# A change to a kernel

A Trainium2 kernel in Tile for eight cores. Each change is traced through the code before it is run; then its result is given, and at the end why.

## The inputs

From the reference program:

~~~python
D_MODEL = 2048
BATCH = 1
SEQ = 256
DEPTH = 1
MIX_WIDTH = D_MODEL
ATTN_WIDTH = MIX_WIDTH // 2
SSM_WIDTH = MIX_WIDTH - ATTN_WIDTH
HEAD_DIM = 64
N_Q_HEADS = ATTN_WIDTH // HEAD_DIM
KV_RATIO = 8
N_KV_HEADS = N_Q_HEADS // KV_RATIO
KV_DIM = N_KV_HEADS * HEAD_DIM
WINDOW = 128
SSM_GROUP = 16
N_SSM_GROUPS = SSM_WIDTH // SSM_GROUP
STATE = 64
IN_COLS = ATTN_WIDTH + 2 * KV_DIM + SSM_WIDTH
D_FF = ((8 * D_MODEL // 3 + 255) // 256) * 256
CONV_WIDTH = 3
EPS = 1e-6
NEG = -1e30
kernel_name = "hybrid_swa_s5_convffn_sandwich_adaln"
~~~

The reference program's inputs, by name, type and shape, before any split over the cores:

~~~text
x: bfloat16 [1, 256, 2048]
c: bfloat16 [1, 2048]
w_ada: bfloat16 [1, 2048, 12288]
b_ada: bfloat16 [1, 12288]
g_pre_mix: bfloat16 [1, 2048]
g_post_mix: bfloat16 [1, 2048]
w_in: bfloat16 [1, 2048, 2304]
attn_sinks: bfloat16 [1, 16]
lam_re: bfloat16 [1, 64, 64]
lam_im: bfloat16 [1, 64, 64]
log_step: bfloat16 [1, 64]
ssm_b_re: bfloat16 [1, 64, 64, 16]
ssm_b_im: bfloat16 [1, 64, 64, 16]
ssm_c_re: bfloat16 [1, 64, 16, 64]
ssm_c_im: bfloat16 [1, 64, 16, 64]
ssm_d: bfloat16 [1, 64, 16]
w_glu: bfloat16 [1, 1024, 1024]
g_attn_out: bfloat16 [1, 1024]
g_ssm_out: bfloat16 [1, 1024]
w_out: bfloat16 [1, 2048, 2048]
g_pre_ffn: bfloat16 [1, 2048]
g_post_ffn: bfloat16 [1, 2048]
w_up: bfloat16 [1, 2048, 11264]
conv_w: bfloat16 [1, 3, 11264]
conv_b: bfloat16 [1, 11264]
w_down: bfloat16 [1, 5632, 2048]
~~~

## The kernel

This version passes the check below. Parts that the changes do not touch are left out, as marked.

~~~python
import math
from concourse import mybir
import concourse.bass as bass
BF = mybir.dt.bfloat16
F32 = mybir.dt.float32
ALU = mybir.AluOpType
ACTF = mybir.ActivationFunctionType
AX = mybir.AxisListType
M8 = ("core_a", "core_b", "hbm")
EPS = 1e-6
MAGIC = 12582912.0
TWO_PI = 6.283185
def input_shard_spec():
    return {
        "attn_sinks": (None, M8),
        "lam_re": (None, M8, None),
        "lam_im": (None, M8, None),
        "log_step": (None, M8),
        "ssm_b_re": (None, M8, None, None),
        "ssm_b_im": (None, M8, None, None),
        "ssm_c_re": (None, M8, None, None),
        "ssm_c_im": (None, M8, None, None),
# ... lines 23 to 27 left out
def kernel(tc, ins, outs):
    nc = tc.nc
    V, A, G, T, SY = nc.vector, nc.scalar, nc.gpsimd, nc.tensor, nc.sync
    pid = SY.partition_id()
    pidv = V.partition_id()
    out = outs[0]
    def dep(inst, on):
        tc.add_manual_dep(
            inst.ins, on.ins.name,
            mybir.DependencyInfo(mybir.DependencyClass.Sync, mybir.DependencyReason.DATA),
            reason="load order",
        )
# ... lines 40 to 42 left out
    ):
        def bank(name, dt=F32, shape=None):
            shape = shape or [128, 512 if dt == F32 else 1024]
            return PS.tile(shape, dt, name=name, tag="b")
        am = P.tile([128, 8, 4], F32, name="am")
        ar = P.tile([128, 8, 6], F32, name="ar")
        ag = P.tile([128, 8, 2], F32, name="ag")
        zg = P.tile([128, 8, 256], BF, name="zg")
        qs = P.tile([128, 8, 4], F32, name="qs")
        rM = [P.tile([128, 8, 256], BF, name=f"rM{i}") for i in range(2)]
        hg = P.tile([128, 8, 2, 256], BF, name="hg")
        yg = [P.tile([p_, 8, 256], BF, name=f"yg{i}") for i, p_ in enumerate((128, 64, 64))]
# ... lines 55 to 58 left out
        ) as cc:
            sem = list(cc.sems)
            def gather(dst, src, i):
                cc.remote_dma_broadcast_einops(dst, src, remote_sem=sem[i], repeat="R p f -> S p R f")
                cc.wait_inc(sem[i], 16, acquire=[dst])
            def scatter(dst, src, i):
                cc.remote_dma_broadcast_einops(dst, src, remote_sem=sem[i], rearrange="R p S f -> S p R f")
                cc.wait_inc(sem[i], 16, acquire=[dst])
            with tc.sbuf_pool(name="early", bufs=1) as E:
                vecs = E.tile([128, 128], BF, name="vecs")
                lam = E.tile([8, 3, 64], BF, name="lam")
                wam = E.tile([128, 16, 512], BF, name="wam")
                x_sb = E.tile([128, 2, 2048], BF, name="x_sb")
                wu_ = E.tile([128, 16, 128], BF, name="wu_")
                wkv = E.tile([128, 16, 256], BF, name="wkv")
                wq = E.tile([128, 16, 128], BF, name="wq")
                hT = E.tile([128, 16, 256], BF, name="hT")
                wout = E.tile([128, 2, 2048], BF, name="wout")
                wglu = E.tile([128, 8, 128], BF, name="wglu")
                war = E.tile([128, 16, 768], BF, name="war")
                xo = E.tile([32, 2048], BF, name="xo")
                cvec = P.tile([88, 2, 64], BF, name="cvec")
                wgf = P.tile([128, 16, 256], BF, name="wgf")
                xr = ins["x"][0].rearrange("(n p) f -> p n f", p=128)
                SY.dma_start(x_sb[:, 0], xr[:, 0])
                A.dma_start(lam[:, 1], ins["lam_im"][0])
                SY.dma_start(lam[:, 0], ins["lam_re"][0])
                A.dma_start(lam[:, 2, 0:1], ins["log_step"][0].rearrange("(g o) -> g o", o=1))
                SY.dma_start(vecs[0:16], ins["c"][0].rearrange("(k p) -> k p", p=128))
                SY.dma_start(x_sb[:, 1], xr[:, 1])
                wadr = ins["w_ada"][0].rearrange("(k p) n -> p k n", p=128)
                for q in range(4):
                    SY.dma_start(wam[:, 4 * q:4 * q + 4], wadr[:, 4 * q:4 * q + 4, bass.ds(pid * 512, 512)])
                badav = E.tile([96, 128], BF, name="badav")
                SY.dma_start(badav[:], ins["b_ada"][0].rearrange("(k p) -> k p", p=128))
                SY.dma_start(vecs[16:32], ins["g_pre_mix"][0].rearrange("(k p) -> k p", p=128))
                dvec = E.tile([128, 1], BF, name="dvec")
                vec2 = E.tile([128, 128], BF, name="vec2")
                sinkb = E.tile([128, 2], BF, name="sinkb")
                win = ins["w_in"][0].rearrange("(k p) n -> p k n", p=128)
                wu_ld = []
                for q in range(4):
                    wu_ld.append(SY.dma_start(wu_[:, 4 * q:4 * q + 4], win[:, 4 * q:4 * q + 4, bass.ds(pid * 128 + 1280, 128)]))
                ident = P.tile([128, 128], BF, name="ident")
                G.memset(ident[:], 1.0)
                G.affine_select(ident[:], ident[:], pattern=[[-1, 128]], compare_op=ALU.is_equal, fill=0.0, base=0, channel_multiplier=1)
                braw = E.tile([128, 2, 4, 16], BF, name="braw")
                G.dma_start(braw[:, 0], ins["ssm_b_re"][0].rearrange("(gp g2) p h -> (g2 p) gp h", g2=2))
                G.dma_start(braw[:, 1], ins["ssm_b_im"][0].rearrange("(gp g2) p h -> (g2 p) gp h", g2=2))
                NB = 64
                iot = E.tile([128, NB], mybir.dt.int32, name="iot")
                G.iota(iot[:], pattern=[[1, NB]], base=0, channel_multiplier=0)
                iotf = E.tile([128, NB], F32, name="iotf")
                G.tensor_copy(iotf[:], iot[:])
                craw = E.tile([128, 2, 2, 64], BF, name="craw")
                for i, nme in enumerate(("ssm_c_re", "ssm_c_im")):
                    G.dma_start(craw[:, i, 0], ins[nme][0].rearrange("g h p -> (g h) p"))
                sel = E.tile([128, 2, 64], BF, name="sel")
                mh = P.tile([128, 1], F32, name="mh")
                V.memset(mh[:], -0.5)
                wz = P.tile([128, 512], BF, name="wz")
                V.memset(wz[:], 0.0)
                epst = P.tile([128, 1], F32, name="epst")
                V.memset(epst[:], EPS)
                dum = P.tile([128, 2], F32, name="dum")
                V.memset(dum[:], 0.5)
                eb = E.tile([128, 2, 4, 4, 2, 16], BF, name="eb")
                V.memset(eb[:], 0.0)
                ce = E.tile([128, 2, 4, 2, 16], BF, name="ce")
                V.memset(ce[:], 0.0)
                for d in range(2):
                    V.tensor_copy(sel[:, d], ident[:, bass.ds((pidv // 4) * 64, 64)])
                identf = E.tile([8, 8], F32, name="identf")
                V.tensor_copy(identf[:], ident[0:8, 0:8])
                ca = E.tile([128, 2, 4, 4, 2, 16], BF, name="ca")
                V.memset(ca[:], 0.0)
                uz = E.tile([128, 4, 4, 64], BF, name="uz")
                V.memset(uz[:], 0.0)
                kt_sb = E.tile([128, 4, 128], BF, name="kt_sb")
                V.memset(kt_sb[:], 0.0)
                on2 = E.tile([128, 2], BF, name="on2")
# ... lines 140 to 142 left out
                on1 = E.tile([128, 1], BF, name="on1")
                V.memset(on1[:], 1.0 / 1024)
                mask = E.tile([128, 3, 128], BF, name="mask")
                V.memset(mask[:], 0.0)
                ones = E.tile([128, 128], BF, name="ones")
                V.memset(ones[:], 1.0)
                o2048 = P.tile([128, 128], BF, name="o2048")
                V.memset(o2048[:], 1.0 / 2048)
                def table(fn):
                    A.activation(dum[:, 1:2], dum[:, 0:1], fn)
                def warm(n):
                    wps_ = bank("warm")
                    for _ in range(n):
                        T.matmul(wps_[:], lhsT=ident[:], rhs=wz[:], start=True, stop=True)
                table(ACTF.Tanh)
                dt = E.tile([8, 1], F32, name="dt")
                A.activation(dt[:], lam[:, 2, 0:1], ACTF.Exp)
                lf = E.tile([8, 4, 2, 64], F32, name="lf")
# ... lines 161 to 168 left out
                lt = E.tile([128, 4, 4], F32, name="lt")
# ... lines 170 to 172 left out
                vps = bank("vps", BF)
                T.transpose(vps[:, 0:16], vecs[0:16, :], ident[0:16, 0:16])
                warm(6)
                cT = E.tile([128, 16], F32, name="cT")
                V.tensor_copy(cT[:], vps[:, 0:16])
                fr = E.tile([128, 4, 4], F32, name="fr")
# ... lines 179 to 183 left out
                NA = 20 + 4 * NB
                ang = E.tile([128, 2, NA], F32, name="ang")
                rnd = E.tile([128, 2, NA], F32, name="rnd")
                pw = E.tile([128, 4, 5], F32, name="pw")
                p4 = E.tile([128, 4], F32, name="p4")
                p4r = E.tile([128, 4], F32, name="p4r")
                ssq = E.tile([128, 2], F32, name="ssq")
                xrs = E.tile([128, 2], F32, name="xrs")
                mg = E.tile([128, 4, 5], F32, name="mg")
                cth = E.tile([128, 16], F32, name="cth")
                cact = P.tile([128, 16], BF, name="cact")
# ... lines 195 to 217 left out
                bl = E.tile([128, 2, 4, 16], F32, name="bl")
                blt = E.tile([128, 2, 2, 4, 16], F32, name="blt")
# ... lines 220 to 222 left out
                G.tensor_tensor(bl[:, 1], blt[:, 0, 1], blt[:, 1, 0], ALU.subtract)
                G.dma_start(dvec[:], ins["ssm_d"][0].rearrange("g (h o) -> (g h) o", o=1))
                G.dma_start(vec2[0:1], ins["g_attn_out"][:, :])
                G.dma_start(vec2[1:2], ins["g_ssm_out"][:, :])
                dec = E.tile([128, 2, 4, 64], F32, name="dec")
                for i in range(2):
                    G.tensor_copy(dec[:, i], mg[:, :, 4:5].broadcast_to([128, 4, 64]))
                G.memset(dec[:, :, :, 0:1], 0.0)
                xp = E.tile([128, 2, 4, 64], BF, name="xp")
                G.memset(xp[:, :, :, 0:1], 0.0)
                sc = E.tile([128, 2, NA], F32, name="sc")
                pam = bank("pam")
                def ada_mix(k0, k1):
                    for k in range(k0, k1):
                        for m in range(4):
                            T.matmul(pam[:, m:m + 1], lhsT=wam[:, k, 128 * m:128 * m + 128], rhs=cact[:, k:k + 1], start=(k == 0 and m == 0), stop=(k == 15), skip_group_check=True)
                def x_tr(n, q):
                    tp = bank("tp", BF, [128, 8, 128])
                    for k in range(8):
                        T.transpose(tp[:, k], x_sb[:, n, 128 * (8 * q + k):128 * (8 * q + k) + 128], ident[:])
                    dst = hT[:, 8 * q:8 * q + 8, 128 * n:128 * n + 128]
                    if (n, q) == (1, 0):
                        V.tensor_copy(dst, tp[:])
                    else:
                        A.copy(dst, tp[:])
                warm(1)
                x_tr(0, 0)
# ... lines 250 to 252 left out
                ak = E.tile([128, 2, 4, 5], F32, name="ak")
                V.tensor_tensor(ak[:, 0], mg[:], sc5[:, 1], ALU.mult)
                V.tensor_tensor(ak[:, 1], mg[:], sc5[:, 0], ALU.mult)
                gk = E.tile([128, 2, 4, 4], F32, name="gk")
                V.tensor_tensor(gk[:], ak[:, :, :, 1:5], ak[:, :, :, 0:4], ALU.subtract)
                tb = E.tile([128, 4, 4, 4, 16], F32, name="tb")
                S4 = [128, 4, 4, 16]
                def bk(ap):
                    return ap.rearrange("p g k -> p k g").unsqueeze(3).broadcast_to(S4)
                def bb(i):
                    return bl[:, i].unsqueeze(1).broadcast_to(S4)
# ... lines 264 to 274 left out
                s4 = E.tile([128, 4], F32, name="s4")
                A.copy(s4[:], pam[:, 0:4])
                gather(am[:], s4[:], 0)
                for d in range(2):
                    s = slice(64 * d, 64 * d + 64)
                    e = G if d else V
                    V.tensor_tensor(eb[s, 0, :, :, d], tb[s, 0], tb[s, 1], ALU.subtract)
                    e.tensor_tensor(eb[s, 1, :, :, d], tb[s, 2], tb[s, 3], ALU.add)
                dep(wu_ld[2], tb_i)
                A.copy(craw[:, :, 1], craw[:, :, 0])
                vps2 = bank("vps2", BF)
                T.transpose(vps2[:, 0:96], badav[:], ident[0:96, 0:96])
                T.transpose(vps2[:, 96:128], vecs[0:32, :], ident[0:32, 0:32])
                badaT = P.tile([128, 96], F32, name="badaT")
                gT = P.tile([128, 128], F32, name="gT")
                A.copy(badaT[:], vps2[:, 0:96])
                A.copy(gT[:, 0:32], vps2[:, 96:128])
                g_pre, g_post, g_pre2, g_post2 = (gT[:, 16 + 16 * i:32 + 16 * i] for i in range(4))
                for i in (0, 2):
# ... lines 294 to 297 left out
                for i in range(2):
                    T.transpose(cps[:, 128 * i:128 * i + 128], craw[:, i].rearrange("p d s -> p (d s)"), ident[:])
                warm(2)
                cst = E.tile([128, 2, 4, 16], BF, name="cst")
                for d in range(2):
                    s = slice(64 * d, 64 * d + 64)
                    src = cps[s, 0:256].rearrange("p (i gp g2 h) -> p i gp g2 h", i=2, gp=4, g2=2)[:, :, :, d]
                    A.copy(cst[s], src)
                    A.copy(ce[s, 0, :, d], src[:, 0])
                    A.mul(ce[s, 1, :, d], src[:, 1], -1.0)
                SY.dma_start(wkv[:], win[:, :, 1024:1280])
                SY.dma_start(wq[:], win[:, :, bass.ds(pid * 128, 128)])
                for i, nme in enumerate(("g_post_mix", "g_pre_ffn", "g_post_ffn")):
                    SY.dma_start(vec2[32 + 16 * i:48 + 16 * i], ins[nme][0].rearrange("(k p) -> k p", p=128))
                SY.dma_start(wglu[:], ins["w_glu"][0].rearrange("(k p) n -> p k n", p=128))
                SY.dma_start(sinkb[:], ins["attn_sinks"][0:1, :].broadcast_to([128, 2]))
                wo = ins["w_out"][0]
                SY.dma_start(wout[:, 0], wo[bass.ds(pid * 128, 128), :])
                war_ld = []
                def ld_war(q):
                    war_ld.append(SY.dma_start(war[:, q], wadr[:, q, bass.ds(pid * 768 + 4096, 768)]))
                for q in range(4):
                    ld_war(q)
                wout1_ld = SY.dma_start(wout[:, 1], wo[bass.ds(pid * 128 + 1024, 128), :])
                SY.dma_start(xo[:], ins["x"][0][bass.ds(pid * 32, 32), :])
                for q in range(4, 16):
                    ld_war(q)
                amv = E.tile([128, 32], F32, name="amv")
                V.tensor_tensor(amv[:], am[:].rearrange("p r f -> p (r f)"), badaT[:, 0:32], ALU.add)
                a1 = E.tile([128, 16], F32, name="a1")
                V.scalar_tensor_tensor(a1[:], amv[:, 16:32], 1.0, g_pre, ALU.add, ALU.mult)
                for k in range(16):
                    e = (0, 1, 0, 2, 0, 1, 0, 2, 0, 1, 0, 2, 0, 1, 0, 0)[k]
                    if e == 1:
                        A.activation(hT[:, k], hT[:, k], ACTF.Identity, bias=amv[:, k:k + 1], scale=a1[:, k:k + 1])
                    else:
                        (G if e else V).tensor_scalar(hT[:, k], hT[:, k], a1[:, k:k + 1], amv[:, k:k + 1], ALU.mult, ALU.add)
                wps = [bank(f"wps{i}", BF, [128, 4, 128]) for i in range(2)]
                wb = E.tile([128, 2, 4, 128], BF, name="wb")
                for i in range(2):
                    for k in range(4):
                        T.transpose(wps[i][:, k], eb[:, i, k].rearrange("p g d h -> p (g d h)"), ident[:])
                pu = bank("pu", F32, [128, 256])
                for k in range(16):
                    T.matmul(pu[:], lhsT=wu_[:, k], rhs=hT[:, k], start=(k == 0), stop=(k == 15))
                A.copy(wb[:, 0], wps[0][:])
                V.tensor_copy(wb[:, 1], wps[1][:])
                kt_ps = bank("kt_ps", F32, [128, 4, 128])
# ... lines 346 to 348 left out
                rc = E.tile([128, 256], BF, name="rc")
                G.tensor_copy(rc[:], sc[:, 1, 20:])
                tcx = E.tile([128, 4, 4, 4, 16], F32, name="tcx")
                def ba(i):
                    return ak[:, i, :, 1:5].rearrange("p g k -> p k g").unsqueeze(3).broadcast_to(S4)
                def bc(i):
                    return cst[:, i].unsqueeze(1).broadcast_to(S4)
# ... lines 356 to 359 left out
                for d in range(2):
                    s = slice(64 * d, 64 * d + 64)
                    G.tensor_tensor(ca[s, 0, :, :, d], tcx[s, 0], tcx[s, 1], ALU.subtract)
                    G.tensor_tensor(tcx[s, 3], tcx[s, 3], tcx[s, 2], ALU.add)
                    G.tensor_scalar(ca[s, 1, :, :, d], tcx[s, 3], -1.0, None, ALU.mult)
                u = E.tile([128, 4, 64], BF, name="u")
                A.copy(u[:], pu[:].rearrange("p (c j) -> p j c", j=4))
                for gp in range(4):
                    sl = slice(32 * gp, 32 * gp + 32)
                    (A.copy if gp == 3 else V.tensor_copy)(uz[sl, gp], u[sl])
                rs_ = E.tile([128, 2, 256], BF, name="rs_")
                A.copy(rs_[:, 0], sc[:, 0, 20:])
                A.mul(rs_[:, 1], sc[:, 0, 20:], -1.0)
                dvf = E.tile([128, 1], F32, name="dvf")
                V.tensor_copy(dvf[:], dvec[:])
                dgD = E.tile([128, 128], BF, name="dgD")
                V.tensor_scalar(dgD[:], ident[:], dvf[:, 0:1], None, ALU.mult)
                pw_ = [bank(f"pw{i}", F32, [128, 4, 64]) for i in range(2)]
                for i in range(2):
                    for j in range(4):
                        T.matmul(pw_[i][:], lhsT=wb[:, i, 3 - j], rhs=uz[:, :, j], start=(j == 0), stop=(j == 3))
                pwb = E.tile([128, 2, 256], BF, name="pwb")
                for i in range(2):
                    A.copy(pwb[:, i], pw_[i][:].rearrange("p g c -> p (g c)"))
                for gp in range(4):
                    sl = slice(32 * gp, 32 * gp + 32)
                    A.copy(kt_sb[sl, :, sl], kt_ps[sl, :, sl])
                table(ACTF.Gelu_apprx_tanh)
                pk = bank("pk", F32, [128, 256])
                for k in range(16):
                    T.matmul(pk[:], lhsT=wkv[:, k, 0:128], rhs=hT[:, k], start=(k == 0), stop=(k == 15))
                kb = E.tile([128, 256], BF, name="kb")
                A.copy(kb[:], pk[:])
                kT = E.tile([128, 256], BF, name="kT")
                pq = bank("pq", F32, [128, 256])
                for k in range(16):
                    T.matmul(pq[:], lhsT=wq[:, k], rhs=hT[:, k], start=(k == 0), stop=(k == 15))
                    if k == 7:
                        pk2 = bank("pk2", F32, [128, 256])
                        T.matmul(pk2[:], lhsT=sel[:].rearrange("p d c -> p (d c)"), rhs=kb[:], start=True, stop=True)
                        A.copy(kT[:], pk2[:])
                        vps3 = bank("vps3", BF)
                        T.transpose(vps3[:, 0:80], vec2[0:80, :], ident[0:80, 0:80])
                        A.copy(gT[:, 32:80], vps3[:, 32:80])
                        A.copy(gT[:, 80:82], vps3[:, 0:2])
                qT = E.tile([128, 256], BF, name="qT")
                A.mul(qT[:], pq[:], 0.125)
                t1 = E.tile([128, 2, 256], BF, name="t1")
                t2 = E.tile([128, 2, 256], BF, name="t2")
# ... lines 409 to 413 left out
                wr = E.tile([128, 512], BF, name="wr")
                V.tensor_tensor(wr[:], t1[:].rearrange("p i n -> p (i n)"), t2[:].rearrange("p i n -> p (i n)"), ALU.add)
                xs = E.tile([128, 2, 256], BF, name="xs")
                V.tensor_tensor_scan(xs[:].rearrange("p i n -> p (i n)"), dec[:].rearrange("p i g c -> p (i g c)"), wr[:], 0.0, ALU.mult, ALU.add)
                t3 = E.tile([128, 2, 4, 64], BF, name="t3")
                t4 = E.tile([128, 2, 4, 64], BF, name="t4")
# ... lines 420 to 428 left out
                for gp in range(4):
                    s = slice(32 * gp, 32 * gp + 32)
                    for j in range(4):
                        for i in range(2):
                            T.matmul(py[s, j], lhsT=ca[:, i, j, gp].rearrange("p d h -> p (d h)"), rhs=xp[:, i, gp], start=False, stop=(i == 1), skip_group_check=True, tile_position=(0, 32 * gp))
                z = E.tile([128, 256], BF, name="z")
# ... lines 435 to 438 left out
                sinkf = E.tile([128, 2], F32, name="sinkf")
                mx = E.tile([128, 2, 2], F32, name="mx")
                ngm = E.tile([128, 2, 2], F32, name="ngm")
                rsum = E.tile([128, 2, 2], F32, name="rsum")
                es = E.tile([128, 2, 2], F32, name="es")
                rinv = E.tile([128, 2, 2], F32, name="rinv")
                attn = E.tile([128, 256], BF, name="attn")
                pss = []
                for hh in range(2):
                    b = slice(64 * hh, 64 * hh + 64)
                    ps = bank(f"pss{hh}")
                    pss.append(ps)
                    T.matmul(ps[:, 0:384], lhsT=ident[:], rhs=mask[:].rearrange("p a b -> p (a b)"), start=True, stop=False, skip_group_check=True)
                    T.matmul(ps[:, 0:128], lhsT=qT[b, 0:128], rhs=kT[b, 0:128], start=False, stop=True, skip_group_check=True)
                    T.matmul(ps[:, 128:384], lhsT=qT[b, 128:256], rhs=kT[b, 0:256], start=False, stop=True, skip_group_check=True)
# ... lines 454 to 456 left out
                pr = E.tile([128, 2, 384], BF, name="pr")
                for hh in range(2):
# ... lines 459 to 461 left out
                    V.tensor_scalar(ngm[:, hh], mx[:, hh], -1.0, None, ALU.mult)
                    for n, (c0, c1) in enumerate(cuts):
                        A.activation(pr[:, hh, c0:c1], pss[hh][:, c0:c1], ACTF.Exp, bias=ngm[:, hh, n:n + 1], accum_out=rsum[:, hh, n:n + 1])
                V.tensor_tensor(es[:], sb2, mx[:], ALU.subtract)
                A.activation(es[:], es[:], ACTF.Exp)
                zh = E.tile([128, 256], BF, name="zh")
# ... lines 468 to 472 left out
                vv = E.tile([128, 2, 2, 64], BF, name="vv")
                for d in range(2):
                    V.tensor_copy(vv[:, :, d], pv[:, :, bass.ds((pidv // 4) * 64, 64)])
                pT = E.tile([128, 2, 3, 128], BF, name="pT")
                def p_tr(hh):
                    tp = bank("tpp", BF, [128, 3, 128])
                    for q in range(3):
                        T.transpose(tp[:, q], pr[:, hh, 128 * q:128 * q + 128], ident[:])
                    V.tensor_copy(pT[:, hh], tp[:])
                p_tr(0)
# ... lines 483 to 486 left out
                gth = E.tile([128, 256], BF, name="gth")
                A.activation(gth[:], pg[:], ACTF.Tanh, scale=0.5)
                rinv2 = E.tile([128, 2, 2], F32, name="rinv2")
# ... lines 490 to 492 left out
                dgr = E.tile([128, 2, 2, 64], F32, name="dgr")
                G.tensor_copy(dgr[:], rinv[:].rearrange("p h n -> p n h").unsqueeze(3).broadcast_to([128, 2, 2, 64]))
                ssm = E.tile([128, 256], BF, name="ssm")
                sqs = [E.tile([128, 256], BF, name=f"sq{i}") for i in range(2)]
                for hh in range(2):
                    b = slice(64 * hh, 64 * hh + 64)
                    po = bank("po", F32, [128, 256])
                    T.matmul(po[:, 0:128], lhsT=vv[:, 0].rearrange("p d c -> p (d c)"), rhs=pT[:, hh, 0], start=True, stop=True)
                    T.matmul(po[:, 128:256], lhsT=vv[:, 0].rearrange("p d c -> p (d c)"), rhs=pT[:, hh, 1], start=True, stop=False)
                    T.matmul(po[:, 128:256], lhsT=vv[:, 1].rearrange("p d c -> p (d c)"), rhs=pT[:, hh, 2], start=False, stop=True)
                    if hh:
                        A.copy(attn[b], po[b])
                    else:
                        V.tensor_copy(attn[b], po[b])
                V.scalar_tensor_tensor(ssm[:], gth[:], 1.0, zh[:], ALU.add, ALU.mult)
# ... lines 508 to 516 left out
                st = E.tile([128, 4], F32, name="stk")
                sth = E.tile([128, 2, 2], F32, name="sth")
# ... lines 519 to 526 left out
                def ada_rest(k0, k1):
                    for k in range(k0, k1):
                        for m in range(6):
                            T.matmul(par[:, m:m + 1], lhsT=war[:, k, 128 * m:128 * m + 128], rhs=cact[:, k:k + 1], start=(k == 0 and m == 0), stop=(k == 15), skip_group_check=True)
                xops = bank("xops", BF, [128, 16, 32])
                for kt in range(16):
                    T.transpose(xops[:, kt], xo[:, 128 * kt:128 * kt + 128], ident[0:32, 0:32])
                xoT = P.tile([128, 2, 256], BF, name="xoT")
                ada_rest(0, 2)
                warm(6)
                rr = E.tile([128, 4], F32, name="rr")
# ... lines 538 to 540 left out
                dg = E.tile([128, 4, 128], BF, name="dg")
# ... lines 542 to 546 left out
                for n in range(4):
                    T.matmul(pbs[n // 2][:, 128 * (n % 2):128 * (n % 2) + 128], lhsT=dg[:, n], rhs=ident[:], start=True, stop=True)
                def hv(ap, h):
                    return ap.rearrange("p (s h t) -> p s h t", h=2, t=16)[:, :, h]
                sas = [E.tile([128, 2, 128], BF, name=f"sa{i}") for i in range(2)]
                for h in range(2):
                    for i, act in enumerate(acts):
                        V.tensor_tensor(sas[i][:, h].rearrange("p (s t) -> p s t", t=16), hv(pbs[i][:], h), hv(act[:], h), ALU.mult)
                A.copy(xoT[:].rearrange("p h (k t) -> p k h t", t=16), xops[:].rearrange("p k (h t) -> p k h t", h=2))
                xsq = E.tile([128, 16, 32], BF, name="xsq")
                A.activation(xsq[:].rearrange("p k t -> p (k t)"), xops[:].rearrange("p k t -> p (k t)"), ACTF.Square)
                ssn, atn = sas
                mS = [E.tile([128, 8, 256], BF, name=f"mS{i}") for i in range(2)]
                groups = ((0, 4), (4, 8), (8, 12), (12, 14), (14, 16))
                def proj(h, gi):
                    k0, k1 = groups[gi]
                    pm = bank("pm", F32, [128, k1 - k0, 128])
                    for kt in range(k0, k1):
                        T.matmul(pm[:, kt - k0], lhsT=wout[:, 1, 128 * kt:128 * kt + 128], rhs=ssn[:, h], start=(kt == k0), stop=False, skip_group_check=True)
                        T.matmul(pm[:, kt - k0], lhsT=wout[:, 0, 128 * kt:128 * kt + 128], rhs=atn[:, h], start=False, stop=True, skip_group_check=True)
                    return pm
                def proj_out(h, gi, pm, e):
                    k0, k1 = groups[gi]
                    dv = mS[h][:].rearrange("p s (k t) -> p k s t", t=16)
                    src = pm[:].rearrange("p k (s t) -> p k s t", t=16)
                    return A.copy(dv[:, k0:k1], src) if e else V.tensor_copy(dv[:, k0:k1], src)
                for gi in range(5):
                    proj_out(0, gi, proj(0, gi), (0, 1, 0, 1, 1)[gi])
                scatter(rM[0][:], mS[0][:], 2)
                ada_rest(2, 16)
                s8 = E.tile([128, 6], F32, name="s8")
                s8_i = A.copy(s8[:], par[:, 0:6])
                gather(ar[:], s8[:], 4)
                pxq = bank("pxq")
                for kt in range(16):
                    T.matmul(pxq[:, 0:32], lhsT=o2048[:], rhs=xsq[:, kt], start=(kt == 0), stop=(kt == 15))
                sxq = P.tile([128, 32], F32, name="sxq")
                V.tensor_scalar(sxq[:], pxq[:, 0:32], EPS, None, ALU.add)
                def bt(t):
                    return t[:].unsqueeze(1).broadcast_to([128, 16, 16])
                def k3(ap):
                    return ap.rearrange("p (k t) -> p k t", t=16)
                a6 = P.tile([128, 48], F32, name="a6")
                V.tensor_tensor(a6[:].rearrange("p (r f) -> p r f", f=6), ar[:], badaT[:, 32:80].rearrange("p (r f) -> p r f", f=6), ALU.add)
                c1 = P.tile([128, 16, 16], BF, name="c1")
                c2 = P.tile([128, 16, 16], BF, name="c2")
                c3 = P.tile([128, 16, 16], BF, name="c3")
                c4 = P.tile([128, 2, 16, 8], BF, name="c4")
                def ex(ap):
                    return ap.unsqueeze(2).broadcast_to([128, 16, 16])
                cs = P.tile([128, 3, 16], F32, name="cs")
# ... lines 598 to 601 left out
                xc2 = P.tile([128, 2, 256], BF, name="xc2")
# ... lines 603 to 606 left out
                tts = [P.tile([128, 256], BF, name=f"tt{h}") for h in range(2)]
                s3s = [P.tile([128, 16, 3, 16], BF, name=f"s3{h}") for h in range(2)]
                tcs = [P.tile([128, 256], BF, name=f"tc2{h}") for h in range(2)]
                has = [P.tile([128, 256], BF, name=f"ha{h}") for h in range(2)]
                hos = [P.tile([128, 256], BF, name=f"ho{h}") for h in range(2)]
                rqs = [P.tile([128, 16], F32, name=f"rq{h}") for h in range(2)]
                n1s = [P.tile([128, 16], F32, name=f"n1{h}") for h in range(2)]
                n2s = [P.tile([128, 16], F32, name=f"n2{h}") for h in range(2)]
                r1s = [P.tile([128, 16], BF, name=f"r1{h}") for h in range(2)]
                r2s = [P.tile([128, 16], BF, name=f"r2{h}") for h in range(2)]
                psts = {}
                def mix_in(h):
                    tt, s3, tc2 = tts[h], s3s[h], tcs[h]
                    ps = bank("psm", F32, [128, 256])
                    for r in range(8):
                        T.matmul(ps[:], lhsT=ident[:], rhs=rM[h][:, r], start=(r == 0), stop=(r == 7))
                    V.tensor_tensor(tt[:], ps[:], c1f, ALU.mult)
                    A.activation(s3[:, :, 0], k3(ps[:]), ACTF.Square)
                    V.tensor_tensor(s3[:, :, 1], k3(tt[:]), k3(xoT[:, h]), ALU.mult)
                    V.tensor_tensor(s3[:, :, 2], k3(tt[:]), k3(tt[:]), ALU.mult)
                    V.tensor_tensor(tc2[:], tt[:], c2f, ALU.mult)
                def mix_st(h):
                    pst = psts[h] = bank("pst")
                    for kt in range(16):
                        T.matmul(pst[:, 0:48], lhsT=o2048[:], rhs=s3s[h][:, kt].rearrange("p a t -> p (a t)"), start=(kt == 0), stop=(kt == 15))
                def mix_r1(h):
                    A.activation(rqs[h][:], psts[h][:, 0:16], ACTF.Sqrt, bias=epst[:, 0:1])
                    with nc.allow_low_precision(reason="the scale multiplies bf16 values"):
                        V.reciprocal(r1s[h][:], rqs[h][:])
                def mix_r2(h):
                    pst, r1, n1, n2, ha = psts[h], r1s[h], n1s[h], n2s[h], has[h]
                    V.tensor_tensor(n1[:], pst[:, 32:48], r1[:], ALU.mult)
                    G.tensor_tensor(k3(ha[:]), k3(tcs[h][:]), bt(r1), ALU.mult)
                    V.scalar_tensor_tensor(n2[:], pst[:, 16:32], 2.0, n1[:], ALU.mult, ALU.add)
                    G.tensor_tensor(ha[:], ha[:], xc2[:, h], ALU.add)
                    V.tensor_tensor(n2[:], n2[:], r1[:], ALU.mult)
                    V.tensor_tensor(n2[:], n2[:], sxq[:, 16 * h:16 * h + 16], ALU.add)
                    V.tensor_scalar(n2[:], n2[:], EPS, None, ALU.max)
                    V.reciprocal(n2[:], n2[:])
                    A.activation(r2s[h][:], n2[:], ACTF.Sqrt)
                def mix_h(h):
                    V.tensor_tensor(k3(hos[h][:]), k3(has[h][:]), bt(r2s[h]), ALU.mult)
                    ho_i = V.tensor_tensor(hos[h][:], hos[h][:], c3f, ALU.add)
                    gather(hg[:, :, h], hos[h][:], (5, 8)[h])
                    return ho_i
                warm(1)
                mix_in(0)
                g0 = proj(1, 0)
                proj_out(1, 0, g0, 1)
                g1 = proj(1, 1)
                mix_st(0)
                proj_out(1, 1, g1, 0)
                mix_r1(0)
                g2 = proj(1, 2)
                g3 = proj(1, 3)
                g4 = proj(1, 4)
                proj_out(1, 2, g2, 1)
                proj_out(1, 3, g3, 1)
                proj_out(1, 4, g4, 1)
                mix_r2(0)
                scatter(rM[1][:], mS[1][:], 3)
                ho0_i = mix_h(0)
                warm(8)
                mix_in(1)
            with tc.sbuf_pool(name="late", bufs=1, reuse_waits="tile") as L:
                wur = ins["w_up"][0].rearrange("(k p) n -> p k n", p=128)
                wup, wup_ld = {}, {}
                cuts = ((1, 0, 320), (0, 0, 256), (1, 320, 704), (0, 256, 704))
                for i, (vg, e0, e1) in enumerate(cuts):
                    wup[i] = L.tile([128, 16, e1 - e0], BF, name=f"wup{i}")
                    for h in range(4):
                        k4 = slice(4 * h, 4 * h + 4)
                        wup_ld[i, h] = SY.dma_start(wup[i][:, k4], wur[:, k4, bass.ds(pid * 704 + 5632 * vg + e0, e1 - e0)])
                dep(wup_ld[0, 1], s8_i)
                dep(wup_ld[1, 1], ho0_i)
                def up_cols(m):
                    if m == 5:
                        return ((3, 640 - 256, 64), (0, 0, 64))
                    vg, c = (0, 128 * m) if m < 5 else (1, 128 * m - 704)
                    for i, (v, e0, e1) in enumerate(cuts):
                        if v == vg and e0 <= c and c + 128 <= e1:
                            return ((i, c - e0, 128),)
                cw, cb = ins["conv_w"][0], ins["conv_b"][0]
                for vg in range(2):
                    c0 = pid * 704 + 5632 * vg
                    SY.dma_start(cvec[44 * vg:44 * vg + 33, 0], cw[:, bass.ds(c0, 704)].rearrange("k (r p) -> k r p", p=64))
                    SY.dma_start(cvec[44 * vg + 33:44 * vg + 44, 0], cb[bass.ds(c0, 704)].rearrange("(r p) -> r p", p=64))
                wdn = L.tile([128, 6, 2048], BF, name="wdn")
                wdr = ins["w_down"][0]
                for q in (1, 2, 3, 4):
                    SY.dma_start(wdn[:, q], wdr[bass.ds(pid * 704 + 128 * q, 128), :])
                SY.dma_start(wgf[:], wadr[:, :, bass.ds(pid * 256 + 10240, 256)])
                SY.dma_start(wdn[0:64, 5], wdr[bass.ds(pid * 704 + 640, 64), :])
                SY.dma_start(wdn[:, 0], wdr[bass.ds(pid * 704, 128), :])
                ff = L.tile([128, 6, 256], BF, name="ff")
                V.memset(ff[64:128, 5], 0.0)
                cv = {}
                gl = {}
                pfs = {}
                def up_mm(m, h, ks=range(16)):
                    if m not in pfs:
                        pfs[m] = bank("pf", F32, [128, 8, 2, 16])
                    o = 0
                    for c_, c, w in up_cols(m):
                        for k in ks:
                            lhsT = wup[c_][:, k, c:c + w]
                            if h is None:
                                T.matmul(pfs[m][o:o + w], lhsT=lhsT, rhs=hg[:, :, :, 16 * k:16 * k + 16], start=(k == 0), stop=(k == 15), skip_group_check=True)
                            else:
                                T.matmul(pfs[m][o:o + w, :, h], lhsT=lhsT, rhs=hg[:, :, h, 16 * k:16 * k + 16], start=(k == 0 and h == 0), stop=(k == 15), skip_group_check=True)
                        o += w
                def up_conv(m, after):
                    ps = pfs[m][:].rearrange("p s h t -> p (s h t)")
                    t = L.tile([128, 256], BF, name=f"cv{m}")
                    A.activation(t[:], ps, ACTF.Identity, bias=cvT[:, 3, m:m + 1], scale=cvT[:, 2, m:m + 1])
                    for f, *args in after:
                        if f is gate_half:
                            f(*args)
                    V.scalar_tensor_tensor(t[:, 1:256], ps[:, 0:255], cvT[:, 1, m:m + 1], t[:, 1:256], ALU.mult, ALU.add)
                    V.scalar_tensor_tensor(t[:, 2:256], ps[:, 0:254], cvT[:, 0, m:m + 1], t[:, 2:256], ALU.mult, ALU.add)
                    cv[m] = t
                    for f, *args in after:
                        if f is prod:
                            f(*args)
                def up_tile(m, after=()):
                    if m in pfs:
                        if m > 7:
                            up_mm(m, 0, range(8, 16))
                        up_mm(m, 1)
                    else:
                        up_mm(m, None)
                    up_conv(m, after)
                def gate_half(i, lo):
                    m = 5 + i if not lo else 6 + i
                    src = slice(64, 128) if not lo else slice(0, 64)
                    dst = slice(0, 64) if not lo else slice(64, 128)
                    if i not in gl:
                        gl[i] = L.tile([128, 256], BF, name=f"gl{i}")
                    A.activation(gl[i][dst], cv[m][src], ACTF.Gelu_apprx_tanh)
                def prod(i):
                    n = 128 if i < 5 else 64
                    V.tensor_tensor(ff[0:n, i], gl[i][0:n], cv[i][0:n], ALU.mult)
                up_mm(6, 0, range(8))
                mix_st(1)
                mix_r1(1)
                mix_r2(1)
                ho1_i = mix_h(1)
                table(ACTF.Gelu_apprx_tanh)
                dep(wup_ld[2, 2], ho1_i)
                x1 = [L.tile([128, 2, 16, 8], BF, name=f"x1{h}") for h in range(2)]
                for h in range(2):
                    G.tensor_tensor(k3(tts[h][:]), k3(tts[h][:]), bt(r1s[h]), ALU.mult)
                    G.tensor_tensor(x1[h][:].rearrange("p b t a -> p a b t"), tts[h][:].rearrange("p (a b t) -> p a b t", b=2, t=16), xoT[:, h].rearrange("p (a b t) -> p a b t", b=2, t=16), ALU.add)
                G.tensor_copy(cvec[:, 1], cvec[:, 0])
                G.memset(wdn[64:128, 5], 0.0)
                blk = L.tile([128, 128], F32, name="blk")
                b3 = blk[:].rearrange("p (t a) -> p t a", a=8)
                G.memset(blk[:], 1.0)
                G.affine_select(b3, b3, pattern=[[-8, 16], [0, 8]], compare_op=ALU.is_ge, fill=0.0, base=0, channel_multiplier=1)
                G.affine_select(b3, b3, pattern=[[8, 16], [0, 8]], compare_op=ALU.is_ge, fill=0.0, base=7, channel_multiplier=-1)
                up_mm(6, 0, range(8, 16))
                up_mm(7, 0)
                for k0 in (0, 8):
                    for m in (0, 1):
                        up_mm(m, 0, range(k0, k0 + 8))
                for m in (8, 9, 10):
                    up_mm(m, 0, range(8))
                vps4 = bank("vps4", BF)
                T.transpose(vps4[:, 80:168], cvec[:].rearrange("r d p -> r (d p)"), ident[0:88, 0:88])
                cvT = P.tile([128, 4, 11], F32, name="cvT")
                for vg in range(2):
                    for d in range(2):
                        s = slice(64 * d, 64 * d + 64)
                        r0 = d if vg == 0 else 1 - d
                        m0, n = (11 * vg + r0) // 2, (11 - r0 + 1) // 2
                        A.copy(cvT[s, :, m0:m0 + n], vps4[s, 80 + 44 * vg:124 + 44 * vg].rearrange("p (q r) -> p q r", q=4)[:, :, r0:11:2])
                up_tile(6)
                g6 = ((gate_half, 0, True), (gate_half, 1, False))
                up_tile(7, g6)
                up_tile(0, ((gate_half, 1, True), (gate_half, 2, False)))
                up_tile(1)
                prod(1)
                up_tile(8)
                for m in (9, 10):
                    up_tile(m, ((gate_half, m - 7, True), (gate_half, m - 6, False)))
                up_tile(2, ((gate_half, 4, True), (gate_half, 5, False)))
                prod(2)
                for m in (3, 4):
                    up_tile(m)
                    prod(m)
                up_tile(5)
                gate_half(0, False)
                prod(0)
                prod(5)
                pieces = ((0, 16), (16, 24), (24, 32))
                sF = [L.tile([128, 8, 16 * (t1 - t0)], BF, name=f"sF{i}") for i, (t0, t1) in enumerate(pieces)]
                rF = (rM[0][:], rM[1][:, :, 0:128], rM[1][:, :, 128:256])
                pds = {}
                def down(i, b, a0, a1, ks, first, last, e):
                    t0, t1 = pieces[i]
                    n = t1 - t0
                    key = (i, b, a0)
                    if first:
                        pds[key] = bank("pd", F32, [128, a1 - a0, 8 * n])
                    ps = pds[key]
                    for a in range(a0, a1):
                        kt = 2 * a + b
                        for k in ks:
                            rhs = ff[:, k].rearrange("p (s t) -> p s t", t=32)[:, :, t0:t1]
                            T.matmul(ps[:, a - a0], lhsT=wdn[:, k, 128 * kt:128 * kt + 128], rhs=rhs, start=(first and a == a0 and k == ks[0]), stop=(last and k == ks[-1]), skip_group_check=True)
                    if last:
                        src = ps[:].rearrange("p a (s t) -> p a s t", t=n)
                        dst = sF[i][:].rearrange("p s (b t a) -> p b a s t", b=2, a=8)[:, b, a0:a1]
                        if e:
                            A.copy(dst, src)
                        else:
                            V.tensor_copy(dst, src)
                ov = out[0].rearrange("(r t) (a f) -> (t a) r f", t=32, a=8)
                tails = {}
                def tail_sum(i):
                    n = pieces[i][1] - pieces[i][0]
                    if i:
                        psf = bank("psf", F32, [128, 2, n, 8])
                        for r in range(8):
                            T.matmul(psf[:].rearrange("p b t a -> p (b t a)"), lhsT=ident[:], rhs=rF[i][:, r], start=(r == 0), stop=(r == 7))
                    else:
                        q4 = L.tile([128, 4, 256], BF, name="q4")
                        psf = L.tile([128, 2, n, 8], BF, name="q1")
# ... lines 835 to 837 left out
                    fsq = L.tile([128, 2, n, 8], BF, name=f"fsq{i}")
                    fc = L.tile([128, 2, n, 8], BF, name=f"fc{i}")
# ... lines 840 to 842 left out
                x1T = [L.tile([8 * (t1 - t0), 256], BF, name=f"x1T{i}") for i, (t0, t1) in enumerate(pieces)]
                def x1_tr(i, e):
                    t0, t1 = pieces[i]
                    n = t1 - t0
                    xps = bank("xps", BF, [8 * n, 2, 128])
                    for b in range(2):
                        T.transpose(xps[:, b], x1[t0 // 16][:, b, t0 % 16:t0 % 16 + n].rearrange("p t a -> p (t a)"), ident[:])
                    src = xps[:].rearrange("p b f -> p (b f)")
                    A.copy(x1T[i][:], src) if e else V.tensor_copy(x1T[i][:], src)
                ps3, ypss, srs, yos = {}, {}, {}, {}
                def tail_a(i):
                    n = pieces[i][1] - pieces[i][0]
                    fsq, fc = tails[i]
                    p3 = ps3[i] = bank("p3", F32, [8 * n, 2])
                    for b in range(2):
                        T.matmul(p3[:, 0:1], lhsT=fsq[:, b].rearrange("p t a -> p (t a)"), rhs=o2048[:, 0:1], start=(b == 0), stop=(b == 1), skip_group_check=True)
                    srs[i] = L.tile([8 * n, 1], F32, name=f"sr{i}")
                    V.tensor_copy(srs[i][:], p3[:, 0:1])
                def tail_t(i):
                    n = pieces[i][1] - pieces[i][0]
                    fc = tails[i][1]
                    yps = ypss[i] = bank("yps", BF, [8 * n, 2, 128])
                    for b in range(2):
                        T.transpose(yps[:, b], fc[:, b].rearrange("p t a -> p (t a)"), ident[:])
                def tail_b(i):
                    n = pieces[i][1] - pieces[i][0]
                    p3 = ps3[i]
                    T.matmul(p3[:, 1:2], lhsT=blk[0:8 * n, 0:8 * n], rhs=srs[i][:], start=False, stop=True, skip_group_check=True)
                    tail_t(i)
                    r3 = L.tile([8 * n, 1], F32, name=f"r3{i}")
                    A.activation(r3[:], p3[:, 1:2], ACTF.Sqrt, bias=epst[0:8 * n, 0:1])
                    V.reciprocal(r3[:], r3[:])
                    yo = yos[i] = L.tile([8 * n, 256], BF, name=f"yo{i}")
                    V.scalar_tensor_tensor(yo[:], ypss[i][:].rearrange("p b f -> p (b f)"), r3[:, 0:1], x1T[i][:], ALU.mult, ALU.add)
                def tail_g(i):
                    gather(yg[i][:], yos[i][:], (7, 10, 14)[i])
                def tail_out(i, e):
                    t0, t1 = pieces[i]
                    e.dma_start(ov[8 * t0:8 * t1], yg[i][:])
# ... lines 882 to 896 left out
                s2 = L.tile([128, 2], F32, name="s2")
                A.copy(s2[:], pag[:, 0:2])
                gather(ag[:], s2[:], 12)
                a2 = L.tile([128, 16], F32, name="a2")
# ... lines 901 to 918 left out
                tail_g(0)
                tail_out(0, SY)
                down(2, 1, 0, 4, every, True, True, 0)
                down(2, 1, 4, 6, every, True, True, 1)
# ... lines 923 to 927 left out
                tail_g(1)
                tail_out(1, SY)
                tail_sum(2)
                tail_a(2)
# ... lines 932 to 935 left out
~~~

## The check

Each version is built for the chip and then run in the instruction-level simulator with its race detector on. The run must end, and the outputs must be finite and agree with the reference within bounds. A version can fail by a data race, a semaphore race, a deadlock, NaN or inf, wrong values, a read of memory that it has not written, or a refusal by the build. The simulator fills memory that was never written with NaN and refuses most reads of bytes that still belong to an earlier tile. Tile gives a tile its slot at its first write; tiles of one tag take their slots in the order in which the code first writes them, while other ready work may be reordered; a deadlock over slots is found when the kernel is built. The race detector takes semaphore waits and drains, with what follows from them, as order. Queue order serves between TensorE's matmuls and transposes, except in the row-tile case below; on another engine it does not order a compute instruction's write after an earlier compute instruction's read, whatever the distance. It also counts as data races, when nothing orders them, two engines on one PSUM bank and 32-partition quadrant, reads included; two matmuls from different row tiles of one tiling mode into one bank and quadrant; and two Pool instructions in which different Q7 cores both read or both write the same 16 partitions, the cores being counted from each operand's start partition. A wait on an engine's compute instruction covers its earlier compute instructions. Most reads of SBUF or PSUM bytes last written under another tensor's name are refused, padding included.

## Change 1, to the kernel above

~~~diff
--- before.py
+++ after.py
@@ -666,17 +666,35 @@
                 mix_r2(0)
                 scatter(rM[1][:], mS[1][:], 3)
                 ho0_i = mix_h(0)
+                G.tensor_copy(cvec[:, 1], cvec[:, 0])
                 warm(8)
+                vps4 = bank("vps4", BF)
+                T.transpose(vps4[:, 80:168], cvec[:].rearrange("r d p -> r (d p)"), ident[0:88, 0:88])
+                cvT = P.tile([128, 4, 11], F32, name="cvT")
+                for vg in range(2):
+                    for d in range(2):
+                        s = slice(64 * d, 64 * d + 64)
+                        r0 = d if vg == 0 else 1 - d
+                        m0, n = (11 * vg + r0) // 2, (11 - r0 + 1) // 2
+                        A.copy(cvT[s, :, m0:m0 + n], vps4[s, 80 + 44 * vg:124 + 44 * vg].rearrange("p (q r) -> p q r", q=4)[:, :, r0:11:2])
                 mix_in(1)
             with tc.sbuf_pool(name="late", bufs=1, reuse_waits="tile") as L:
                 wur = ins["w_up"][0].rearrange("(k p) n -> p k n", p=128)
                 wup, wup_ld = {}, {}
+                def ld_cvec():
+                    cw, cb = ins["conv_w"][0], ins["conv_b"][0]
+                    for vg in range(2):
+                        c0 = pid * 704 + 5632 * vg
+                        SY.dma_start(cvec[44 * vg:44 * vg + 33, 0], cw[:, bass.ds(c0, 704)].rearrange("k (r p) -> k r p", p=64))
+                        SY.dma_start(cvec[44 * vg + 33:44 * vg + 44, 0], cb[bass.ds(c0, 704)].rearrange("(r p) -> r p", p=64))
                 cuts = ((1, 0, 320), (0, 0, 256), (1, 320, 704), (0, 256, 704))
                 for i, (vg, e0, e1) in enumerate(cuts):
                     wup[i] = L.tile([128, 16, e1 - e0], BF, name=f"wup{i}")
                     for h in range(4):
                         k4 = slice(4 * h, 4 * h + 4)
                         wup_ld[i, h] = SY.dma_start(wup[i][:, k4], wur[:, k4, bass.ds(pid * 704 + 5632 * vg + e0, e1 - e0)])
+                        if (i, h) == (0, 0):
+                            ld_cvec()
                 dep(wup_ld[0, 1], s8_i)
                 dep(wup_ld[1, 1], ho0_i)
                 def up_cols(m):
@@ -686,11 +704,6 @@
                     for i, (v, e0, e1) in enumerate(cuts):
                         if v == vg and e0 <= c and c + 128 <= e1:
                             return ((i, c - e0, 128),)
-                cw, cb = ins["conv_w"][0], ins["conv_b"][0]
-                for vg in range(2):
-                    c0 = pid * 704 + 5632 * vg
-                    SY.dma_start(cvec[44 * vg:44 * vg + 33, 0], cw[:, bass.ds(c0, 704)].rearrange("k (r p) -> k r p", p=64))
-                    SY.dma_start(cvec[44 * vg + 33:44 * vg + 44, 0], cb[bass.ds(c0, 704)].rearrange("(r p) -> r p", p=64))
                 wdn = L.tile([128, 6, 2048], BF, name="wdn")
                 wdr = ins["w_down"][0]
                 for q in (1, 2, 3, 4):
@@ -757,7 +770,6 @@
                 for h in range(2):
                     G.tensor_tensor(k3(tts[h][:]), k3(tts[h][:]), bt(r1s[h]), ALU.mult)
                     G.tensor_tensor(x1[h][:].rearrange("p b t a -> p a b t"), tts[h][:].rearrange("p (a b t) -> p a b t", b=2, t=16), xoT[:, h].rearrange("p (a b t) -> p a b t", b=2, t=16), ALU.add)
-                G.tensor_copy(cvec[:, 1], cvec[:, 0])
                 G.memset(wdn[64:128, 5], 0.0)
                 blk = L.tile([128, 128], F32, name="blk")
                 b3 = blk[:].rearrange("p (t a) -> p t a", a=8)
@@ -771,15 +783,6 @@
                         up_mm(m, 0, range(k0, k0 + 8))
                 for m in (8, 9, 10):
                     up_mm(m, 0, range(8))
-                vps4 = bank("vps4", BF)
-                T.transpose(vps4[:, 80:168], cvec[:].rearrange("r d p -> r (d p)"), ident[0:88, 0:88])
-                cvT = P.tile([128, 4, 11], F32, name="cvT")
-                for vg in range(2):
-                    for d in range(2):
-                        s = slice(64 * d, 64 * d + 64)
-                        r0 = d if vg == 0 else 1 - d
-                        m0, n = (11 * vg + r0) // 2, (11 - r0 + 1) // 2
-                        A.copy(cvT[s, :, m0:m0 + n], vps4[s, 80 + 44 * vg:124 + 44 * vg].rearrange("p (q r) -> p q r", q=4)[:, :, r0:11:2])
                 up_tile(6)
                 g6 = ((gate_half, 0, True), (gate_half, 1, False))
                 up_tile(7, g6)
~~~

### Trace

1. The diff, hunk by hunk.
 - Hunk 1a: `G.tensor_copy(cvec[:, 1], cvec[:, 0])` now follows `ho0_i = mix_h(0)`. It touches the SBUF tile `cvec` [88, 2, 64] BF.
 - Hunk 1b: after `warm(8)` come `vps4 = bank("vps4", BF)` (tag "b"), one transpose of `cvec` into columns 80 to 167, the tile `cvT`, and four `A.copy` instructions.
 - Hunk 1c: `ld_cvec()` is defined in the `late` block and holds four SY DMAs into `cvec[..., 0]`. It is called at `(i, h) == (0, 0)`, behind `wup_ld[0, 0]`.
 - Hunk 2: the old place of these four DMAs, behind the `wup` loads, is removed.
 - Hunk 3: the old `G.tensor_copy` after the `x1` sums is removed.
 - Hunk 4: the old `vps4`, transpose, `cvT` and copies before `up_tile(6)` are removed.

2. Where the code issues these lines. The `early` block ends with `warm(8)`, the new `vps4` lines and `mix_in(1)`. `with tc.sbuf_pool(name="late", ...)` stands one indent further left than the body of the early block, so Python reaches it only afterwards. `ld_cvec` is a function local to the late block, and its only printed call is in the `wup` loop. The order in which the code issues the accesses of `cvec` is therefore:
 - first `G.tensor_copy(cvec[:, 1], cvec[:, 0])`;
 - second `T.transpose(vps4[:, 80:168], cvec[:]..., ident[0:88, 0:88])`;
 - third the four `SY.dma_start(cvec[...], ...)`.

3. The old order, for comparison. The DMAs stood in the late block behind the `wup` loads, the Pool copy came after `mix_h(1)`, and the transpose came before `up_tile(6)`. That is write, copy, read. The new order is copy, read, write.

4. Does something earlier write `cvec[:, 0]`? `cvec = P.tile([88, 2, 64], BF, name="cvec")` in the early block only names the tile. A search of the printed early lines finds no DMA, memset or copy with `cvec` as destination before the new Pool line: the memsets name `mh`, `wz`, `epst`, `dum`, `eb`, `ce`, `ca`, `uz`, `kt_sb`, `on1`, `mask`, `ones`, `o2048`, `ident`, `dec` and `xp`, and the early DMAs name other tiles. Some early lines are left out, but the diff keeps the four DMAs as the load of the convolution weights and merely moves them, so the printed text shows one writer of half 0.

5. Could the tracking of dependencies put the DMA in front of the copy? Dependencies are recorded as each instruction is traced. When the Pool copy is traced, `cvec[:, 0]` has no writer, so the copy receives no wait on a load. When the first DMA is traced later, it is a write to bytes with earlier readers, so it becomes a write after read and waits for the copy and the transpose. The recorded edge runs from the copy to the DMA, the reverse of what the values need. No `dep(...)` call joins a `cvec` DMA to the copy; the printed calls name `wu_ld[2]`, `wup_ld[0, 1]`, `wup_ld[1, 1]` and `wup_ld[2, 2]`. The scheduler may move ready work, but not against that edge.

6. What the machine does with numbers. The Pool copy reads 88 partitions of 64 BF elements, 128 bytes each, at half 0, and writes the 128 bytes of half 1. The tile takes its slot at its first write, which is this same instruction's write of half 1, so its input bytes have never been written under the name `cvec`. `P` holds the long-lived tiles. If those bytes are fresh, they hold the NaN fill. If another tile held them before, the read is refused because they were last written under another name. Both cases are a read of memory that this tile never wrote.

7. What follows from the read. The transpose takes all of `cvec` as [88, 128], halves 0 and 1, into `vps4[:, 80:168]`. For the first trip `vg=0, d=0`, `s` is 0 to 63, `r0=0`, `m0=0`, `n=6`, and `cvT[0:64, :, 0:6]` is filled from columns 80 to 123. For the last trip `vg=1, d=1`, `r0=0`, `m0=5`, `n=6`, which fills `cvT[64:128, :, 5:11]` from columns 124 to 167. The indices fit, yet every value comes from unwritten bytes. `up_conv` then uses `bias=cvT[:, 3, m:m + 1]` and `scale=cvT[:, 2, m:m + 1]` on every tile, so NaN would spread to `ff` and the output if the run got that far. The real weights land in `cvec` afterwards, and no printed instruction reads them again.

8. The remaining places. Is the transpose legal? BF in and BF out into a BF bank, with 88 unit-step columns starting at column 80, which is byte 160: an even count on a 4-byte boundary. The Trainium skill's PSUM page says such pairs of 2-byte elements land at their own addresses, so the form is sound.

9. Does the new `vps4` hold up the banks? In the order of first writes it comes after the `warm(8)` bank and before `psm` of `mix_in(1)`. Its readers are four ScalarE copies that depend on the transpose, which depends on the Pool copy. None of them waits for `mix_in(1)` or for a late load, so the slot returns. The number of slots is in a left-out line, but no cycle is visible.

10. Can the SY queue lock up? The four DMAs now stand before `wup_ld[0, 1]` and wait for the Pool copy and the transpose. The Pool copy sits behind the Pool work of `mix_r2(0)`, and that work needs `rM[0]`, `par` and the `ar` gather, none of which needs a `cvec` or `wup` load. No loop closes. The added waits cost time only.

11. Could it be a data race instead? The write-after-read edge orders the DMAs behind the copy and the transpose by semaphore, and the transpose is ordered behind the copy through `cvec[:, 1]`. The accesses are ordered, but in the wrong sense.

12. Weighing. The deciding fault is certain on every schedule: the copy reads `cvec[:, 0]` before any instruction has written it. It is met at that Pool copy, before NaN could reach `cvT` or an output, so the unwritten read ranks above NaN. A refusal by the builder remains possible but less likely. The forecast is a failure by a read of memory never written.

Verdict before the run: it reads memory that it has not written, or goes out of bounds (chance of passing: 3 in 100).

### Result

The version read memory that it had not written, or went out of bounds.

~~~text
concourse.bass_interp.WorkerFailure: Worker process crashed during simulation: 1 (exit code 1), 2 (exit code 1), 3 (exit code 1), 4 (exit code 1), 5 (exit code 1), 6 (exit code 1), 7 (exit code 1), 8 (exit code 1)
Worker 1 raised RuntimeError: Attempt to read data for sbuf tensor cvec_135 (id: 29) accessed memory that's uninitialized
(The other workers' errors are in this exception's `raised`, and on stderr.)
~~~

## Trying a fix

Steps 4 to 6 found it: `cvec_135` (id 29) in worker 1's message is `cvec`, read by the moved `G.tensor_copy` while `ld_cvec()` comes only in the late block. All eight workers crashed. The four loads must be issued first, so they go behind the `war` loads.

~~~diff
--- before.py
+++ after.py
@@ -323,4 +323,11 @@
                 for q in range(4, 16):
                     ld_war(q)
+                def ld_cvec():
+                    cw, cb = ins["conv_w"][0], ins["conv_b"][0]
+                    for vg in range(2):
+                        c0 = pid * 704 + 5632 * vg
+                        SY.dma_start(cvec[44 * vg:44 * vg + 33, 0], cw[:, bass.ds(c0, 704)].rearrange("k (r p) -> k r p", p=64))
+                        SY.dma_start(cvec[44 * vg + 33:44 * vg + 44, 0], cb[bass.ds(c0, 704)].rearrange("(r p) -> r p", p=64))
+                ld_cvec()
                 amv = E.tile([128, 32], F32, name="amv")
                 V.tensor_tensor(amv[:], am[:].rearrange("p r f -> p (r f)"), badaT[:, 0:32], ALU.add)
@@ -682,10 +689,4 @@
                 wur = ins["w_up"][0].rearrange("(k p) n -> p k n", p=128)
                 wup, wup_ld = {}, {}
-                def ld_cvec():
-                    cw, cb = ins["conv_w"][0], ins["conv_b"][0]
-                    for vg in range(2):
-                        c0 = pid * 704 + 5632 * vg
-                        SY.dma_start(cvec[44 * vg:44 * vg + 33, 0], cw[:, bass.ds(c0, 704)].rearrange("k (r p) -> k r p", p=64))
-                        SY.dma_start(cvec[44 * vg + 33:44 * vg + 44, 0], cb[bass.ds(c0, 704)].rearrange("(r p) -> r p", p=64))
                 cuts = ((1, 0, 320), (0, 0, 256), (1, 320, 704), (0, 256, 704))
                 for i, (vg, e0, e1) in enumerate(cuts):
@@ -694,6 +695,4 @@
                         k4 = slice(4 * h, 4 * h + 4)
                         wup_ld[i, h] = SY.dma_start(wup[i][:, k4], wur[:, k4, bass.ds(pid * 704 + 5632 * vg + e0, e1 - e0)])
-                        if (i, h) == (0, 0):
-                            ld_cvec()
                 dep(wup_ld[0, 1], s8_i)
                 dep(wup_ld[1, 1], ho0_i)
~~~

The four loads cover rows 0 to 32, 33 to 43, 44 to 76 and 77 to 87 of half 0, all 88, and are now recorded before the Pool copy, which waits for them. The transpose then reads both halves written. `cvec` belongs to `P`, so no space is added. The remaining risk is the early `vps4` bank or a second fault that the crash hid; both look small. Chance of passing: 88 in 100.

The patched version passed the check.

The pass confirms the cause, and the check finds no second fault in what the patched version keeps of the change; on a chip the patched version was not run. The patch cures the fault: the loads feed the copy, which stays early with the transpose and the `cvT` copies. It gives up the place of the loads behind `wup_ld[0, 0]`, and they now follow the `war` loads in the code. The printed lines show no other place to mend.

## Why change 1 failed

The rule that decides the case is in the check's text: a version fails by a read of memory that it has not written. Tile orders accesses as the code issues them, so a load issued after its reader waits for that reader.

Before the change, the loads, the Pool copy and the transpose all stood in the `late` block in that order, and each waited for the one before it.

The result on a chip would be wrong too (not run): the code fills `cvT` from stale SBUF bytes, and the weights land after their only readers.

The trace in hindsight. The forecast was right, and by the true cause. Step 2 decided it, with steps 4 and 5; these hold.

Step 4 rested partly on left-out early lines; the message settles that they do not write all of these bytes first. Step 6 left two cases open; the message says uninitialized, which points to the first case. Steps 9 and 10 rest on an unseen slot count and unseen lines. The build ended and the simulator started, so no deadlock over slots was found. The patched version keeps the early place of `vps4` and passed, so that place alone does no harm there.

To carry over. When a load or its first reader is moved in Tile, check that the load still comes before the reader in the order in which the code issues them, across the boundaries of `with` blocks, because a later-issued load waits for the reader instead of feeding it.
